# A change to a kernel

A Trainium2 kernel in raw Bass. Each change is traced through the code before it is run; then its result is given, and at the end why.

## The inputs

From the reference program:

~~~python
D_MODEL = 1024
BATCH = 1
SEQ = 256
DEPTH = 2
GRID_W = 64
CTX_LEN = 256
N_EVEN = (DEPTH + 1) // 2
N_ODD = DEPTH // 2
N_MOD = 9
DEEPNORM_ALPHA = (2.0 * DEPTH) ** 0.25
DEEPNORM_BETA = (8.0 * DEPTH) ** -0.25
LN_EPS = 1e-5
RMS_EPS = 1e-6
MACARON_WEIGHT = 0.5
FFN_HIDDEN = ((8 * D_MODEL // 3 + 255) // 256) * 256
HYENA_WIDTH = D_MODEL // 2
HYENA_ORDER = 2
HYENA_FILTERS = HYENA_ORDER - 1
HYENA_PROJ = (HYENA_ORDER + 1) * HYENA_WIDTH
HYENA_BANDS = 16
HYENA_EMB = 1 + 2 * HYENA_BANDS
HYENA_FILTER_HIDDEN = 64
HYENA_FAST_DECAY = 0.3
HYENA_SLOW_DECAY = 1.5
HYENA_TARGET = 1e-2
GLA_WIDTH = D_MODEL - HYENA_WIDTH
GLA_HEADS = 4
GLA_DV = GLA_WIDTH // GLA_HEADS
GLA_DK = GLA_DV // 2
GLA_QK = GLA_HEADS * GLA_DK
GLA_RANK = 16
GLA_TAU = 16.0
GLA_CHUNK = 64
EVEN_SIZES = (HYENA_PROJ, GLA_QK, GLA_QK, GLA_WIDTH, GLA_WIDTH, GLA_RANK, GLA_RANK)
EVEN_IN = HYENA_PROJ + 2 * GLA_QK + 2 * GLA_WIDTH + 2 * GLA_RANK
ATTN_HEAD_DIM = 128
ATTN_KV_HEADS = 2
~~~

The reference program's inputs, by name, type and shape:

~~~text
x: float32 [1, 256, 1024]
c: float32 [1, 1024]
ctx: float32 [1, 256, 1024]
c_ctx: float32 [1024]
ada_w: float32 [2, 1024, 9216]
ada_b: float32 [2, 9216]
ln_g: float32 [2, 3, 1024]
ln_b: float32 [2, 3, 1024]
ffn_w1: float32 [2, 2, 1024, 5632]
ffn_w2: float32 [2, 2, 2816, 1024]
even_w_in: float32 [1, 1024, 3104]
even_w_out: float32 [1, 1024, 1024]
hyena_conv_w: float32 [1, 3, 1536]
hyena_conv_b: float32 [1, 1536]
hyena_f_w1: float32 [1, 33, 64]
hyena_f_b1: float32 [1, 64]
hyena_f_fr1: float32 [1, 64]
hyena_f_w2: float32 [1, 64, 64]
hyena_f_b2: float32 [1, 64]
hyena_f_fr2: float32 [1, 64]
hyena_f_w3: float32 [1, 64, 1024]
hyena_f_b3: float32 [1, 1024]
hyena_skip: float32 [1, 1, 512]
gla_gate_up: float32 [1, 2, 16, 256]
gla_gate_b: float32 [1, 2, 256]
gla_norm_g: float32 [1, 128]
attn_w_in: float32 [1, 1024, 1536]
attn_w_out: float32 [1, 1024, 1024]
attn_q_norm: float32 [1, 128]
attn_k_norm: float32 [1, 128]
~~~

## The kernel

This version passes the check below. Parts that the changes do not touch are left out, as marked.

~~~python
from contextlib import ExitStack
import numpy as np
import concourse.bass as bass
from concourse import mybir
ALU = mybir.AluOpType
ACT = mybir.ActivationFunctionType
F32 = mybir.dt.float32
F32R = mybir.dt.float32r
I32 = mybir.dt.int32
AX_X = mybir.AxisListType.X
P = 128
D = 1024
KC = D // P
# ... lines 14 to 24 left out
HYW = D // 2
# ... lines 26 to 39 left out
RING = 7
HI_RING = 6
AHEAD = 4
UCOL = 1024
# ... lines 44 to 144 left out
def make_plan():
# ... lines 146 to 210 left out
        half, t = divmod(b, 2)
        p.job(("w_used", at + QUARTERS * (half + 1)) if t else ("q_done", half + 1), ("q_read", b + 1))
    p.mark(("kv_late", 0))
    at = p.base[("o_kv", 0)][0]
    p.job(("k_done", 2), ("k_read", 3))
    p.job(("w_used", at + 2), ("k_read", 4))
    p.job(("v_done", 2), ("ov_read", 2))
    p.job(("w_used", at + 4), ("ov_read", 3))
    p.mark(("attn", 0))
    p.job(("p_turned", 2 * QH - 1), ("pt_read", 2 * QH - 1))
    p.job(("p_turned", 2 * QH), ("pt_read", 2 * QH))
    p.job(("attn_o", QH - 1), ("attn_o_read", QH - 1))
    p.job(("attn_o", QH), ("attn_o_read", QH))
    proj("o_out", KC, "z_ready")
# ... lines 225 to 231 stand in the diff
    "silu_ready", "hraw_ready", "hhi_ready", "h_ready",
    "part_done", "mean_bcast", "z_ready", "s1_added", "sq_ready", "s2_added", "stat_sums", "diag_ready", "stat_bcast",
    "norm_step", "centred", "t_ready", "ahi_ready", "am_ready", "ah_ready", "a_ready", "out_ready", "out_stored", "dve_link", "act_link",
    "filter_h", "filter_h_read", "filter_sin", "filter_taps", "taps_read", "taps_mixed", "taps_squared", "squares_added",
    "spectrum", "spectrum_read", "nyquist", "nyquist_read", "tap_norm", "tap_norm_read",
    "low_read", "qk_read", "v_read", "gate_pre", "gate_read", "gate_abs", "gate_ln",
    "gate_rest", "gate_exp", "gla_ops", "hy_mid", "hy_read", "zf_ready", "att_even", "att", "att_read", "att_kept", "att_masked",
    "kst_turned", "kst_read", "ds", "ds_read", "state_ready", "g_read", "o_lower", "o_done", "o_sq",
    "o_scaled", "o_turned", "gla_out", "z_turned", "zt_read",
    "dft", "dft_read", "spec_out", "idft", "idft_read", "cat", "cat_hi", "cat_ready",
    "k_read", "ov_read", "q_done", "q_read", "q_squared", "qr_ready", "k_done", "v_done", "k_squared", "kr_ready",
    "gain_diag", "gain_rows", "rope_made", "q_turned", "qT_read", "k_turned", "kT_read", "scores", "scores_read", "smax",
    "p_ready", "p_turned", "pt_read", "attn_o", "attn_o_read", "attn_hi",
)
def hybrid_trunk(nc, x_t, par_d, w1_d, w2_d, ada_d, ew_d, ev_d, eo_d, ow_d, ov_d, oo_d, gu_d,
                 fw1_d, fw2_d, fw3_d, feats_d, window_d, dft_d, idft_d, bound_d, rope_d, out):
    plan = make_plan()
    NU = len(plan.units)
    with ExitStack() as ctx:
        s = {n: ctx.enter_context(nc.semaphore(n)) for n in SEMAPHORES}
        raw_in = [ctx.enter_context(nc.semaphore(f"raw_in{i}")) for i in range(RING)]
# ... lines 253 to 293 left out
        raw = put("raw", [P, RING, UCOL])
        w_lo = put("w_lo", [P, RING, UCOL], F32R, at=RAW)
        w_hi = put("w_hi", [P, HI_RING, UCOL], F32R)
# ... lines 297 to 309 left out
        spec = put("spec", [P, 5, HYW], at=X + 84 * K)
# ... lines 311 to 314 left out
        window = put("window", [P, 4, HYW], at=X + 24 * K)
# ... lines 316 to 321 left out
        taps = put("taps", [P, 4, HYW], at=X + 42 * K)
# ... lines 323 to 385 left out
        def fbank(i):
            return bank[4 + i % 2]
# ... lines 388 to 397 left out
        def hi_of(n):
            return aside[n][0][:] if n in aside else w_hi[:, hi_at[n] % HI_RING]
        def lo_of(n):
            return aside[n][1][:] if n in aside else w_lo[:, (n - 1) % RING]
# ... lines 402 to 421 left out
        def unit_source(n):
            kind, at, cols = plan.units[n]
            if kind == "w1":
                layer, f, j, g = at
                return w1_d[layer, f, j, g]
# ... lines 427 to 442 left out
            if kind == "o_q":
                half, m = at
                heads = slice(KVH + HALF * half, KVH + HALF * (half + 1))
# ... lines 446 to 454 left out
            return plan.base[(name, 0)][1]
        def first_unit(name):
            return plan.base[(name, 0)][0]
        block = ctx.enter_context(nc.Block())
        @block.sync
        def _(sp):
            pos = [0]
            def load_unit(n):
                cols = plan.units[n][2]
                if n - RING + 1 in aside:
                    sp.wait_ge(s["lo_ready"], n - RING + 1)
                elif n >= RING - 1:
                    sp.wait_ge(s["w_used"], n - RING + 2)
                room = raw[:, n % RING, 0:cols]
# ... lines 469 to 474 stand in the diff
                    pos[0] += 1
            def load_ada(a, p):
                if p >= 2:
                    sp.wait_ge(s["ada_used"], ada_before(a) + p - 1)
                layer, slot = ADA_ORDER[a]
                k, third = divmod(p, 3)
                sp.dma_start(ada[:, p % 2, :], ada_d[layer, slot, k][:, third * THIRD:(third + 1) * THIRD])\
                    .then_inc(ada_in[p % 2], 16)
            def load_first(d):
                if d >= QUEUE:
                    sp.wait_ge(s["first_used"], d - QUEUE + 1)
                room = first[:, d % QUEUE, :]
                if d < GATE_Q:
                    g, q = divmod(d, PAIRS)
                    for kk in range(2):
                        src = ada_d[0, 0, 2 * q + kk].rearrange("p (s c) -> p s c", s=3)
                        sp.dma_start(room.rearrange("p (k s c) -> p k s c", k=2, s=2)[:, kk],
                                     src[:, 0:2, g * 2 * P:(g + 1) * 2 * P]).then_inc(first_in[d % QUEUE], 16)
                else:
                    sp.dma_start(room, ada_d[0, 0, d - GATE_Q][:, 2 * D:3 * D]).then_inc(first_in[d % QUEUE], 16)
            for t, d in ((feats, feats_d), (fw1, fw1_d), (fw2, fw2_d)):
                sp.dma_start(t[:], d).then_inc(s["filter_in"], 16)
            def load_x(g):
                sp.dma_start(hz[:, 2 * g:2 * g + 2, :], x_t[:, 2 * g:2 * g + 2, :]).then_inc(x_in[g], 16)
# ... lines 499 to 510 stand in the diff
            for d in range(GATE_Q, GATE_Q + KC):
                load_first(d)
            for fi, (_, _, _, _, adas) in enumerate(FFNS):
                for half in range(2):
                    a = ADA_ORDER.index(adas[half]) if adas[half] else None
                    n0, _ = plan.base[("w1", fi, half)]
                    steps = ada_steps(a) if a else []
                    for step in range(STEPS):
                        load_to(n0 + 2 * step + RING - 1)
                        if a and step == (1 if a == 1 else 0):
                            if a == 1:
                                sp.wait_ge(s["first_used"], GATE_Q + KC)
                            else:
                                sp.wait_ge(s["ada_turned"], turned_before(a))
                            if a == 3:
                                sp.wait_ge(s["gla_out"], GH)
# ... lines 527 to 532 left out
                if fi == 0 or fi == 2:
                    load_to(plan.base[("w1", fi + 1, 0)][0])
                if fi == 3:
                    load_to(NU)
            for c in range(KC):
                sp.wait_ge(s["out_ready"], c + 1)
                sp.dma_start(out[c * P:(c + 1) * P, :], hz[:, c, 0:SEQ]).then_inc(s["out_stored"], 16)
            sp.wait_ge(s["out_stored"], 16 * KC)
        @block.gpsimd
        def _(pool):
            g = nc.gpsimd
            g.memset(scolp[:], 0.0).then_inc(s["scol_zeroed"], 1)
# ... lines 545 to 550 left out
            def add_squares(m):
                for c, w in z_order(m):
                    if 0 < c < KC - 1:
                        cols = slice(0, T if m < 4 else SEQ) if w is None else slice(w * SEQ, (w + 1) * SEQ)
# ... lines 555 to 583 left out
        def _(act):
            A = nc.scalar
            pos, links = [0], [0]
            act.dma_start(par[:], par_d).then_inc(s["par_in"], 16)
            act.dma_start(fw3[:], fw3_d).then_inc(s["taps_in"], 16)
            def scale_ada(a, p):
                k, third = divmod(p, 3)
                act.wait_ge(ada_in[p % 2], 16 * (ada_loads(a) + p // 2 + 1))
                act.wait_ge(s["silu_c"], 2)
                for w in range(2 if a < 5 else 1):
                    ins = A.activation(acc[:, w, third * THIRD:(third + 1) * THIRD], ada[:, p % 2, :], ACT.Copy,
                                       scale=scol[:, w, k:k + 1])
                ins.then_inc(s["ada_used"], 1)
            def link(ins):
                links[0] += 1
                ins.then_inc(s["act_link"], 1)
                act.wait_ge(s["act_link"], links[0])
            def split_hi(n):
                cols = plan.units[n][2]
                act.wait_ge(raw_in[n % RING], 16 * (n // RING + 1))
                if n in aside:
                    if aside[n][2]:
                        act.wait_ge(s["w_used"], aside[n][2])
                elif hi_at[n] >= HI_RING:
                    act.wait_ge(s["w_used"], ringed[hi_at[n] - HI_RING] + 1)
                A.copy(hi_of(n)[:, 0:cols], raw[:, n % RING, 0:cols]).then_inc(s["hi_ready"], 1)
            def split_to(n):
# ... lines 611 to 616 stand in the diff
                if c >= 2:
                    act.wait_ge(s["a_ready"], c - 1)
                for dst, done in ((a_hi[:, c, :], "ahi_ready"), (tmp_b[:, c % 2, :], "am_ready")):
                    for w in range(2):
                        cols = slice(w * SEQ, (w + 1) * SEQ)
                        ins = A.activation(dst[:, cols], hz[:, c, cols], ACT.Identity,
                                           bias=acol[:, 0, w, 1, c:c + 1], scale=acol[:, 0, w, 0, c:c + 1])
                    ins.then_inc(s[done], 1)
            def apply_norm(m, w, c):
                n = m + 1
                cols = slice(w * SEQ, (w + 1) * SEQ)
                at = input_at(n, w, c)
                if c == 0:
                    act.wait_ge(s["mod_cols"], n)
                act.wait_ge(s["t_ready"], norm_at(m, w, c))
# ... lines 632 to 644 left out
            def square_z(m, c, w=None):
                g0 = w or 0
                cols = slice(0, T if m < 4 else SEQ) if w is None else slice(w * SEQ, (w + 1) * SEQ)
# ... lines 648 to 675 left out
            def ffn(fi):
                nt = FFNS[fi][3]
                def hidden_step(n, m, j):
                    act.wait_ge(s["w_used"], n + 1)
                    A.activation(tmp_a[:, m % 2, 0:nt], jbank(j0 + n - n0)[:, 0:nt], ACT.Silu)\
# ... lines 681 to 685 left out
                    A.copy(h_hi[:, j, 0:nt], tmp_b[:, m % 2, 0:nt]).then_inc(s["hhi_ready"], 1)
# ... lines 687 to 690 left out
                for half in range(2):
                    a = ADA_ORDER.index(FFNS[fi][4][half]) if FFNS[fi][4][half] else None
                    n0, j0 = plan.base[("w1", fi, half)]
                    n1 = plan.base[("w2", fi, half)][0]
                    m0 = (2 * fi + half) * HH
                    split_to(n0 + AHEAD)
                    for j in range(HH):
                        hidden_step(n0 + 2 * j, m0 + j, j)
                    for oc in range(SPLIT_FROM[m] if half else KC):
                        split_to(n1 + 2 * oc + 4)
                        if half == 1 and oc > 0:
                            square_z(m, oc - 1)
                if SPLIT_FROM[m] < KC:
                    square_z(m, SPLIT_FROM[m] - 1)
            def filter_and_slot_0():
                for layer in range(2):
# ... lines 707 to 728 stand in the diff
                    split_to(E_U + e + 4)
                    job_ready(act, first_job("e_qk") + e)
                    A.copy(qk[:, e, :], jbank(first_job("e_qk") + e)[:]).then_inc(s["qk_read"], 1)
                split_to(first_unit("e_v") + 6)
                for e in range(4):
                    j = first_job("gate_pre") + e
                    job_ready(act, j)
                    A.activation(ga[:, e, :], jbank(j)[:], ACT.Abs, bias=pcol("gate_b", e)).then_inc(s["gate_abs"], 1)
                split_to(first_unit("e_hy") + 4)
                act.wait_ge(s["gate_abs"], 4)
                for e in range(4):
                    ins = A.activation(ga[:, e, :], ga[:, e, :], ACT.Exp, scale=-1.0)
                link(ins)
                for e in range(4):
# ... lines 743 to 762 left out
                for h in range(GH):
# ... lines 764 to 767 left out
                    if h == 0:
                        act.wait_ge(s["zf_ready"], YC)
                        for t in range(TC):
                            act.wait_ge(s["kst_turned"], t + 1)
                            A.copy(kstt[:, t].rearrange("p a b c -> p (a b c)"), bank[4 + t][:]).then_inc(s["kst_read"], 1)
                    elif h < 3:
                        for at in range((h - 1) * NCH // 2, h * NCH // 2):
                            j = plan.base[("ds_job", at)]
                            job_ready(act, j)
                            A.copy(ds_of(DS_ORDER[at]).rearrange("p a b c -> p (a b c)"), jbank(j)[:])\
                                .then_inc(s["ds_read"], 1)
                split_to(first_unit("e_out") + 4)
                for t in range(TC):
                    j = first_job("z_turned") + t
                    job_ready(act, j)
                    A.copy(zt[:, t, :], jbank(j)[:]).then_inc(s["zt_read"], 1)
# ... lines 784 to 790 left out
                for h in range(GH):
                    act.wait_ge(s["gla_out"], h + 1)
                    A.copy(a_hi[:, YC + h, :], go[:, h, :]).then_inc(s["cat_hi"], 1)
                act.wait_ge(s["idft"], YC)
                for c in range(YC):
                    act.wait_ge(s["cat"], c + 1)
                    A.copy(a_hi[:, c, :], yt[:, c, :]).then_inc(s["cat_hi"], 1)
# ... lines 798 to 802 left out
            def odd_mixer():
# ... lines 804 to 821 left out
                def take_q(b):
                    half, t = divmod(b, 2)
                    act.wait_ge(s["q_turned"], b + 1)
                    A.copy(qT[:, HALF * half:HALF * (half + 1), t * P:(t + 1) * P],
# ... lines 826 to 839 left out
                A.copy(vo[:, 0:2, :], bank[5][:].rearrange("p (t x) -> p t x", t=2)).then_inc(s["ov_read"], 1)
# ... lines 841 to 847 left out
                A.copy(vo[:, 2, :], jbank(first_job("kv_late") + 2)[:, 0:KVH * HD]).then_inc(s["ov_read"], 1)
                take_q(2)
                take_q(3)
                for g in range(KVH):
                    act.wait_ge(s["k_turned"], g + 1)
                    A.copy(kT[:, g, :], bank[4 + g][:]).then_inc(s["kT_read"], 1)
# ... lines 854 to 860 left out
                def take_o(h):
                    act.wait_ge(s["attn_o"], h + 1)
                    A.copy(a_hi[:, h, 0:SEQ], head_bank(h)[:, 0:SEQ]).then_inc(s["attn_hi"], 1)
# ... lines 864 to 866 left out
                A.copy(vo[:, 3, :], jbank(first_job("kv_late") + 3)[:, 0:KVH * HD]).then_inc(s["ov_read"], 1)
                for i in range(2 * QH):
# ... lines 869 to 876 left out
                    A.copy(pt[:, h % 2, :, qb, :], turn_bank(i)[:].rearrange("p (c q) -> p c q", c=TC))\
# ... lines 878 to 886 left out
            act.wait_ge(s["par_in"], 16)
            act.wait_ge(s["scol_zeroed"], 1)
# ... lines 889 to 910 left out
        def _(dve):
            V = nc.vector
            pos, links = [0], [0]
# ... lines 914 to 917 left out
            def split_lo(n):
                cols = plan.units[n][2]
                dve.wait_ge(s["hi_ready"], n + 1)
# ... lines 921 to 923 left out
                elif n >= 1:
                    dve.wait_ge(s["lo_ready"], n)
                V.tensor_tensor(lo_of(n)[:, 0:cols], raw[:, n % RING, 0:cols],
                                hi_of(n)[:, 0:cols].bitcast(F32), ALU.subtract).then_inc(s["lo_ready"], 1)
            def split_to(n):
                while pos[0] < min(n, NU):
                    split_lo(pos[0])
                    pos[0] += 1
            def add_ada(a, p):
# ... lines 933 to 938 left out
                cols = slice(third * THIRD, (third + 1) * THIRD)
# ... lines 940 to 983 left out
            def sum_z(m, c, j, half=1, group=None):
# ... lines 985 to 993 left out
                for w in ws:
                    cols = slice(w * SEQ, (w + 1) * SEQ)
# ... lines 996 to 1000 left out
                cols = slice(ws[0] * SEQ, (ws[-1] + 1) * SEQ)
# ... lines 1002 to 1045 left out
            def centre(m, w, c):
                cols = slice(w * SEQ, (w + 1) * SEQ)
# ... lines 1048 to 1051 left out
            def scale(m, w, c):
                cols = slice(w * SEQ, (w + 1) * SEQ)
# ... lines 1054 to 1058 left out
            def lower(m, w, c):
                n = m + 1
                cols = slice(w * SEQ, (w + 1) * SEQ)
                at = input_at(n, w, c)
                dve.wait_ge(s["ahi_ready"], at)
                dve.wait_ge(s["am_ready"], at)
                input_free(dve, n, c)
                V.tensor_tensor(a_lo[:, c, cols], tmp_b[:, c // 2 % 2, c % 2 * SEQ:(c % 2 + 1) * SEQ],
                                a_hi[:, c, cols].bitcast(F32), ALU.subtract).then_inc(s["a_ready"], 1)
            def normalise(m, nu, j0):
                first = SPLIT_FROM[m]
                if first < KC:
# ... lines 1071 to 1085 left out
                    lower(m, 0, 0)
                    sum_z(m, KC - 1, j0 + KC - 1, 1, 1)
                    for c in range(3, KC):
# ... lines 1089 to 1093 left out
                        lower(m, 0, c - 2)
                        norm_step(m, 1, at + 2)
                    lower(m, 0, KC - 2)
                    centre(m, 1, 0)
                    lower(m, 0, KC - 1)
                    for c in range(KC):
# ... lines 1100 to 1104 left out
                        if c >= 1:
                            lower(m, 1, c - 1)
                    lower(m, 1, KC - 1)
                else:
# ... lines 1109 to 1115 left out
                    for c in range(KC):
# ... lines 1117 to 1122 left out
                        if m < 5 and c >= 1:
                            lower(m, 0, c - 1)
                    if m < 5:
                        lower(m, 0, KC - 1)
            def ffn(fi):
                _, _, _, nt, adas = FFNS[fi]
                def hidden_step(n, m, j, pieces):
# ... lines 1130 to 1134 left out
                    V.tensor_tensor(tmp_b[:, m % 2, 0:nt], tmp_a[:, m % 2, 0:nt], jbank(j0 + n - n0 + 1)[:, 0:nt],
                                    ALU.mult).then_inc(s["hraw_ready"], 1)
                    dve.wait_ge(s["hhi_ready"], m + 1)
                    V.tensor_tensor(h_lo[:, j, 0:nt], tmp_b[:, m % 2, 0:nt],
                                    h_hi[:, j, 0:nt].bitcast(F32), ALU.subtract).then_inc(s["h_ready"], 1)
# ... lines 1140 to 1142 left out
                for half in range(2):
                    a = ADA_ORDER.index(adas[half]) if adas[half] else None
                    n0, j0 = plan.base[("w1", fi, half)]
# ... lines 1146 to 1151 left out
                    split_to(n0 + AHEAD)
                    for j in range(HH):
                        hidden_step(n0 + 2 * j, m0 + j, j, pieces(j))
# ... lines 1155 to 1175 left out
            def filter_and_slot_0():
                bias0 = mods[:, 0, 0:2 * KC].rearrange("p (s c) -> p s c", s=2)
                def take_sums(g):
                    dve.wait_ge(s["first_sums"], g + 1)
                    if g >= 2:
                        dve.wait_ge(s["first_turned"], g - 1)
                    V.tensor_copy(sums0[:, g % 2, :], bank[7][:, (g % 4) * P:(g % 4 + 1) * P]).then_inc(s["first_read"], 1)
                def take_cols(g):
                    dve.wait_ge(s["first_turned"], g + 1)
                    got = bank[6][:, 8 * g:8 * g + 8].rearrange("p (s c w) -> p s w c", s=2, c=2)
                    for kind in range(2):
                        b = bias0[:, 1 - kind, 2 * g:2 * g + 2].rearrange("p (w c) -> p w c", w=1).to_broadcast([P, 2, 2])
                        ins = V.tensor_tensor(acol[:, 0, :, kind, 2 * g:2 * g + 2], got[:, 1 - kind], b, ALU.add)
                    ins.then_inc(s["first_cols"], 1)
                def lower(c):
                    dve.wait_ge(s["ahi_ready"], c + 1)
                    dve.wait_ge(s["am_ready"], c + 1)
                    V.tensor_tensor(a_lo[:, c, :], tmp_b[:, c % 2, :], a_hi[:, c, :].bitcast(F32),
                                    ALU.subtract).then_inc(s["a_ready"], 1)
                dve.wait_ge(s["par_in"], 16)
                V.tensor_copy(bias0[:, 0], par[:, COL["ada_b"]:COL["ada_b"] + KC])
                link(V.tensor_scalar(bias0[:, 1], par[:, COL["ada_b"] + KC:COL["ada_b"] + 2 * KC], 1.0, None, ALU.add))
                arg, turns, rest = (taps[0:FHID, i, 0:SEQ] for i in range(3))
                for layer in range(2):
                    dve.wait_ge(s["filter_h"], layer + 1)
                    b, fr = (("f_b1", "f_fr1"), ("f_b2", "f_fr2"))[layer]
                    link(V.tensor_scalar(arg, fbank(layer)[0:FHID, 0:SEQ], pcol(b, 0, FHID), pcol(fr, 0, FHID),
                                         ALU.add, ALU.mult))
                    link(V.tensor_scalar(turns, arg, 1.0 / (2.0 * np.pi), ROUND, ALU.mult, ALU.add))
                    link(V.tensor_scalar(turns, turns, ROUND, None, ALU.subtract))
                    link(V.scalar_tensor_tensor(rest, turns, -TWO_PI_HI, arg, ALU.mult, ALU.add))
# ... lines 1207 to 1237 stand in the diff
                dve.wait_ge(s["nyquist"], 1)
                V.tensor_copy(spec[0:1, 4, :], fbank(10)[0:1, :]).then_inc(s["nyquist_read"], 1)
                dve.wait_ge(s["tap_norm"], 1)
                V.tensor_scalar(stat[:, 0, 0:YC], fbank(11)[:, 0:YC], RMS_EPS, None, ALU.add)\
                    .then_inc(s["tap_norm_read"], 1)
                dve.wait_ge(s["tap_norm_read"], 1)
                rsqrt(kscale[:], stat[:, 0, 0:YC], stat[:, 1, 0:YC])
            def take_gate():
                for hh in range(2):
                    dve.wait_ge(s["first_sums"], 5 + hh)
                    V.tensor_copy(sums0[:, hh, :], bank[7][:, hh * P:(hh + 1) * P]).then_inc(s["first_read"], 1)
                bias = par[:, COL["ada_b"] + 2 * KC:COL["ada_b"] + 3 * KC]
                dve.wait_ge(s["first_turned"], 6)
                for hh in range(2):
# ... lines 1252 to 1260 left out
            def even_mixer():
# ... lines 1262 to 1275 left out
                for e in range(4):
                    dve.wait_ge(s["gate_ln"], e + 1)
                    dve.wait_ge(s["gate_read"], e + 1)
                    link(V.tensor_tensor(gm[:, e, :], gm[:, e, :], ga[:, e, :], ALU.subtract))
# ... lines 1280 to 1286 left out
                    V.tensor_tensor(kst[:, e, :].rearrange("p (c t) -> p c t", t=GCH),
                                    by_chunk[:, :, last:last + 1].to_broadcast([P, NCH, GCH]), by_chunk,
                                    ALU.subtract).then_inc(s["gate_rest"], 1)
# ... lines 1290 to 1350 left out
                def spectra(i):
# ... lines 1352 to 1356 left out
                    V.tensor_tensor(prod[:, 0, :], jbank(j)[:], spec[:, r, :], ALU.mult)
                    V.tensor_tensor(prod[:, 1, :], jbank(j)[:], spec[:, 2 + r, :], ALU.mult).then_inc(s["dft_read"], 1)
                    job_ready(dve, j + 1)
                    V.tensor_tensor(prod[:, 2, :], jbank(j + 1)[:], spec[:, 2 + r, :], ALU.mult)
                    V.tensor_tensor(prod[:, 3, :], jbank(j + 1)[:], spec[:, 4 if r == 0 else 1, :], ALU.mult)\
                        .then_inc(s["dft_read"], 1)
                    dve.wait_ge(s["dft_read"], 2 * i + 2)
                    V.tensor_tensor(yspec[0][:, r, w, :], prod[:, 0, :], prod[:, 2, :], ALU.subtract)
# ... lines 1365 to 1394 left out
                def lower_cat(c, at, src):
                    dve.wait_ge(s["cat_hi"], at + 1)
                    V.tensor_tensor(a_lo[:, c, :], src, a_hi[:, c, :].bitcast(F32), ALU.subtract)\
# ... lines 1398 to 1434 left out
            def odd_mixer():
# ... lines 1436 to 1493 left out
                def lower_o(h):
                    dve.wait_ge(s["attn_hi"], h + 1)
                    V.tensor_tensor(a_lo[:, h, 0:SEQ], head_bank(h)[:, 0:SEQ],
                                    a_hi[:, h, 0:SEQ].bitcast(F32), ALU.subtract).then_inc(s["attn_o_read"], 1)
# ... lines 1498 to 1539 left out
        def _(pe):
# ... lines 1541 to 1544 left out
            def w_tile(n, k, width=P):
                return lambda part: (hi_of, lo_of)[part](n)[:, k * width:(k + 1) * width]
# ... lines 1547 to 1549 left out
            def unit_split(n):
                pe.wait_ge(s["lo_ready"], n + 1)
            def project(n, j, nt):
                unit_split(n)
# ... lines 1554 to 1566 left out
            def first_sum(d):
# ... lines 1568 to 1578 left out
                ins.then_inc(s["first_used"], 1)
                if d < GATE_Q and d % PAIRS == PAIRS - 1:
                    pe.wait_ge(s["first_used"], d + 1)
                    pe.sem_inc(s["first_sums"], 1)
            def turn_sums(g):
                pe.wait_ge(s["first_read"], g + 1)
                pe.matmul(bank[6][:, 8 * g:8 * g + 8], sums0[:, g % 2, :],
                          ident[:].rearrange("p (a r) -> p a r", r=32)[:, :, 0:2], start=True, stop=True)\
                    .then_inc(s["first_turned"], 1)
            def norm_sums(m, w):
                cols = slice(w * SEQ, (w + 1) * SEQ)
# ... lines 1590 to 1606 left out
            def norm_spread(m, w):
                cols = slice(w * SEQ, (w + 1) * SEQ)
                pe.wait_ge(s["diag_ready"], 2 * of_group(m, w) + 2)
                pe.matmul(bank[4 + 2 * w][:, 0:SEQ], ones[:], sq[:, 0, cols], start=True, stop=True)                    .then_inc(s["stat_bcast"], 1)
            def last_outputs(m, j0, units, pair, count):
                first = SPLIT_FROM[m]
                tiles = [(c, n, k, i) for c in range(first, KC) for i, (n, k) in enumerate(units(c))]
                for c, n, k, i in tiles:
                    if i == 0:
                        bank_read(pe, j0 + c)
                    if k == 0:
                        unit_split(n)
# ... lines 1619 to 1634 left out
            def first_four(m, n0, j0, ws):
                n = m + 1
                def part(w, k, u, lhs, rhs):
                    return pe.matmul(jbank(j0 + u)[:, w * SEQ:(w + 1) * SEQ], w_tile(n0 + u, k)(lhs),
                                     tokens(A_IN, k, SEQ, w * SEQ)(rhs), start=(k == w == lhs == rhs == 0),
                                     stop=(k == KC - 1 and rhs == 1), skip_group_check=True)
                for w in ws:
                    side = KC - 3 if w == ws[-1] else KC
                    for k in range(side):
                        pe.wait_ge(s["ahi_ready"], input_at(n, w, k))
                        for u in range(4):
                            if w == k == 0:
                                unit_split(n0 + u)
# ... lines 1648 to 1668 left out
            def ffn(fi):
                _, _, _, nt, adas = FFNS[fi]
                n_sub = SUB_OF_FFN[fi]
                for half in range(2):
                    n0, j0 = plan.base[("w1", fi, half)]
# ... lines 1674 to 1676 left out
                    elif half == 0:
                        first_four(n_sub - 1, n0, j0, (0, 1)[:nt // SEQ])
                    else:
                        for u in range(4):
                            bank_read(pe, j0 + u)
                            project(n0 + u, j0 + u, nt)
                    for u in range(4, 2 * HH):
                        bank_read(pe, j0 + u)
                        project(n0 + u, j0 + u, nt)
# ... lines 1686 to 1693 left out
                    for oc in range(SPLIT_FROM[n_sub] if half else KC):
# ... lines 1695 to 1699 left out
                        for i, (n, k) in enumerate(units(oc)):
                            if k == 0:
                                unit_split(n)
                            if oc == 0 and i == HH - 1:
                                pe.wait_ge(s["h_ready"], m0 + HH)
                            ins = split_product(jbank(j1 + oc)[:, 0:nt], w_tile(n, k), tokens(H_IN, i, nt),
                                                i == 0, i == HH - 1)
                            if i in (UW2[0] - 1, HH - 1):
                                ins.then_inc(s["w_used"], 1)
                    if half and SPLIT_FROM[n_sub] < KC:
                        last_outputs(n_sub, j1, units, H_IN, HH)
            def turn_waves():
                pe.wait_ge(s["odd_in"], 16)
                for i in range(4):
                    pe.transpose(bank[6][:, i * P:(i + 1) * P], rope[:, i * P:(i + 1) * P], ident[:])
                pe.wait_ge(s["gain_diag"], 2)
                pe.matmul(bank[5][:, 0:2 * HD], ones[:], gain_diag[:].rearrange("p q d -> p (q d)"), start=True, stop=True)\
                    .then_inc(s["gain_rows"], 1)
# ... lines 1718 to 1728 stand in the diff
                    pe.wait_ge(s["a_ready"], k + 1)
                    for u in range(4):
# ... lines 1731 to 1736 stand in the diff
                            ins = split_product(jbank(j0 + u)[:], w_tile(n0 + u, k), tokens(A_IN, k, T), False, k == KC - 1)
                        ins.then_inc(s["w_used"], 1)
                def tap(i):
                    if i == 0:
                        pe.wait_ge(s["filter_sin"], 2)
                        pe.wait_ge(s["taps_in"], 16)
                    pe.wait_ge(*((s["filter_h_read"], i + 1) if i < 2 else (s["taps_read"], i - 1)))
                    pe.matmul(fbank(2 + i)[:], fh[:, 1, (i % 2) * P:(i % 2 + 1) * P],
                              fw3[:, (i // 2) * HYW:(i // 2 + 1) * HYW], start=True, stop=True)\
# ... lines 1746 to 1753 stand in the diff
                                        start=(b == 0), stop=(b == 1))
                    ins.then_inc(s["spectrum"], 1)
                pe.wait_ge(s["filter_in"], 48)
                pe.wait_ge(s["ones_made"], 4)
                pe.matmul(fbank(0)[0:FHID, 0:SEQ], fw1[:], feats[:], start=True, stop=True).then_inc(s["filter_h"], 1)
                pe.wait_ge(s["silu_c"], 1)
                first_sum(0)
                first_sum(1)
                pe.wait_ge(s["filter_sin"], 1)
                pe.matmul(fbank(1)[0:FHID, 0:SEQ], fw2[:], fh[0:FHID, 0, :], start=True, stop=True)\
                    .then_inc(s["filter_h"], 1)
                first_sum(2)
                first_sum(3)
                turn_sums(0)
                tap(0)
                tap(1)
# ... lines 1770 to 1784 stand in the diff
                for b in range(2):
                    ins = pe.matmul(fbank(10)[0:1, :], dft0[:, b, SEQ:SEQ + 1], tmix[:, b, :],
                                    start=(b == 0), stop=(b == 1))
                ins.then_inc(s["nyquist"], 1)
                pe.wait_ge(s["spectrum_read"], 4)
                pe.wait_ge(s["squares_added"], 3)
                for c in range(YC):
                    ins = pe.matmul(fbank(11)[:, c:c + 1], tsq[:, 0, c * P:(c + 1) * P], ones[:, 0:1],
                                    start=True, stop=True)
                ins.then_inc(s["tap_norm"], 1)
            def gate_of_slot_0():
                pe.wait_ge(s["first_read"], 4)
                for d in range(GATE_Q, GATE_Q + KC):
                    first_sum(d)
                pe.wait_ge(s["first_used"], GATE_Q + KC)
                pe.sem_inc(s["first_sums"], 2)
                pe.wait_ge(s["first_cols"], 4)
                for hh in range(2):
                    turn_sums(4 + hh)
            def even_mixer():
# ... lines 1805 to 1807 left out
                for m in range(4):
                    n = first_unit("e_v") + m
                    unit_split(n)
# ... lines 1811 to 1832 left out
                def chunk_states(at):
# ... lines 1834 to 1836 left out
                    rows = slice(b * GCH, (b + 1) * GCH)
# ... lines 1838 to 1844 left out
                def gla_pair(ta, tb):
                    for phase in range(2):
# ... lines 1847 to 1849 left out
                        for t, top in ((ta, phase), (tb, 1 - phase)):
                            rows = slice(top * GCH, (top + 1) * GCH)
                            for b in range(2):
                                cc = 2 * t + b
                                cols = slice(cc * GCH, (cc + 1) * GCH)
# ... lines 1855 to 1871 left out
                for odd in range(2):
                    if odd:
                        pe.wait_ge(s["att_even"], 1)
                    for t in range(TC):
                        for e in range(odd, 2 * GH, 2):
                            d, h = divmod(e, GH)
                            rows = slice(odd * GDK, (odd + 1) * GDK)
                            for b in range(2):
                                cols = slice((2 * t + b) * GCH, (2 * t + b + 1) * GCH)
# ... lines 1881 to 1942 left out
                n0, j0 = first_unit("e_out"), first_job("e_out")
                ks = [4, 5, 6, 7, 0, 1, 2, 3]
                def four_out(k, u):
                    return split_product(jbank(j0 + u)[:], w_tile(n0 + u, k), tokens(A_IN, k, T), k == ks[0], k == ks[-1])
                for u in range(4):
                    unit_split(n0 + u)
# ... lines 1949 to 1957 left out
                for c in range(4, SPLIT_FROM[1]):
                    bank_read(pe, j0 + c)
                    project(n0 + c, j0 + c, T)
                last_outputs(1, j0, lambda c: [(n0 + c, k) for k in range(KC)], A_IN, KC)
            def odd_mixer():
                NQ, NKV, J_KV = O_U, first_unit("o_kv"), first_job("kv_late")
                def heads(n, k, count):
                    return lambda part: (hi_of, lo_of)[part](n).rearrange("p (h k c) -> p h k c", h=count, c=HD)[:, :, k, :]
                def by_head(x):
                    return x.rearrange("p (h c) -> p h c", c=HD)
                def q_block(half):
                    for k in range(KC):
                        n = NQ + QUARTERS * half + k // 2
                        if k % 2 == 0:
                            unit_split(n)
                        w = heads(n, k % 2, HALF)
                        pe.wait_ge(s["ahi_ready"], input_at(4, 0, k))
                        for t in range(2):
                            at = slice(t * P, (t + 1) * P)
# ... lines 1977 to 1993 left out
                def k_block(dst, t, fresh=False, last=False):
                    for k in range(KC):
                        n = NKV + k // 4
                        if fresh and k % 4 == 0:
                            unit_split(n)
# ... lines 1999 to 2002 left out
                def v_block(dst, t, ks=range(KC), fresh=False, last=False):
                    for k in ks:
                        n = NKV + 2 + k // 4
                        if fresh and k % 4 == 0:
                            unit_split(n)
# ... lines 2008 to 2084 left out
                n0, j0 = first_unit("o_out"), first_job("o_out")
                def out_part(u, heads):
                    for k in heads:
                        pe.wait_ge(s["attn_o_read"], k + 1)
                        ins = split_product(jbank(j0 + u)[:, 0:SEQ], w_tile(n0 + u, k), tokens(A_IN, k, SEQ),
# ... lines 2090 to 2092 left out
                for u in range(3):
                    unit_split(n0 + u)
# ... lines 2095 to 2101 left out
                for c in range(3, KC):
                    bank_read(pe, j0 + c)
                    project(n0 + c, j0 + c, SEQ)
# ... lines 2105 to 2113 left out
def shape_tables():
# ... lines 2115 to 2122 left out
    back = decay.copy()
    back[0, 0] = 0.0
    window = np.stack([decay[0], decay[1], back[0], back[1]], 1)
# ... lines 2126 to 2129 left out
    fwd_sin, inv_sin = sin.copy(), 2.0 * sin
# ... lines 2131 to 2150 left out
    return [np.ascontiguousarray(a, dtype=np.float32) for a in (feats, window, dft, inv, bound, rope)]
def lay_out(i):
    cols = [
        i["ada_b"].reshape(-1, P), i["ln_g"].reshape(-1, P), i["ln_b"].reshape(-1, P),
        i["c"].reshape(-1, P), i["c_ctx"].reshape(-1, P),
        i["hyena_conv_w"].reshape(-1, P), i["hyena_conv_b"].reshape(-1, P), i["hyena_skip"].reshape(-1, P),
        i["gla_gate_b"].reshape(-1, P), i["gla_norm_g"].reshape(-1, P),
        i["attn_q_norm"].reshape(-1, P), i["attn_k_norm"].reshape(-1, P),
# ... lines 2159 to 2181 left out
    feats, window, dft, inv, bound, rope = shape_tables()
    return [x, par, w1, w2, ada, ew, rows(v, 2), chunks(i["even_w_out"][0]),
            chunks(np.concatenate([o[:, QH * HD:(QH + KVH) * HD], o[:, :QH * HD]], 1)),
            rows(o[:, (QH + KVH) * HD:], 4), chunks(i["attn_w_out"][0]), gu,
            i["hyena_f_w1"][0], i["hyena_f_w2"][0], fw3, feats, window, dft, inv, bound, rope]
# ... lines 2187 to 2199 left out
~~~

## The check

Each version is built for the chip and then run in the instruction-level simulator with its race detector on. The run must end, and the outputs must be finite and agree with the reference within bounds. A version can fail by a data race, a semaphore race, a deadlock, NaN or inf, wrong values, a read of memory that it has not written, or a refusal by the build. The simulator fills memory that was never written with NaN and refuses most reads of bytes that still belong to an earlier tile.

## Change 1, to the kernel above

~~~diff
--- before.py
+++ after.py
@@ -225,7 +225,7 @@
     ffn(3)
     return p
 SEMAPHORES = (
-    "par_in", "first_cols", "first_used", "first_sums", "first_read", "first_turned", "scol_zeroed", "filter_in", "taps_in", "window_in", "dft0_in",
+    "par_in", "first_cols", "first_used", "first_sums", "first_read", "first_turned", "scol_zeroed", "first_hi", "first_lo", "filter_in", "taps_in", "window_in", "dft0_in",
     "gla_in", "dft_in", "odd_in", "ones_made", "fold_made", "rst_made", "silu_c",
     "hi_ready", "lo_ready", "w_used",
     "ada_used", "ada_turned", "mods_summed", "mods_read", "mod_cols",
@@ -469,6 +469,10 @@
                 if plan.units[n][0] in ("o_q", "o_k"):
                     room = room.rearrange("p (h x) -> p h x", h=HALF if plan.units[n][0] == "o_q" else KVH)
                 sp.dma_start(room, unit_source(n)).then_inc(raw_in[n % RING], 16)
+            def load_quarter(g):
+                cols = slice(2 * g * P, 2 * (g + 1) * P)
+                sp.dma_start(raw[:, 0:4, cols].rearrange("p (j u) x -> p j u x", u=2),
+                             w1_d[0, 0, 0:2, :, :, cols].rearrange("j u p x -> p j u x")).then_inc(raw_in[g], 16)
             def load_to(n):
                 while pos[0] < min(n, NU):
                     load_unit(pos[0])
@@ -499,12 +503,14 @@
             for d in range(PAIRS):
                 load_first(d)
             load_x(0)
-            load_to(4)
-            sp.dma_start(window[:], window_d).then_inc(s["window_in"], 16)
+            load_quarter(0)
+            pos[0] = 4
+            sp.dma_start(window[:, 0:3, :], window_d[:, 0:3, :]).then_inc(s["window_in"], 16)
             for g in range(1, 4):
                 for d in range(PAIRS * g, PAIRS * (g + 1)):
                     load_first(d)
                 load_x(g)
+                load_quarter(g)
                 if g == 1:
                     sp.dma_start(dft0[:], dft_d).then_inc(s["dft0_in"], 16)
             load_to(RING - 1)
@@ -611,6 +617,15 @@
                 while pos[0] < min(n, NU):
                     split_hi(pos[0])
                     pos[0] += 1
+            def quarter_hi(g):
+                cols = slice(2 * g * P, 2 * (g + 1) * P)
+                act.wait_ge(raw_in[g], 16)
+                ins = A.copy(w_hi[:, 0:4, cols], raw[:, 0:4, cols])
+                if g < 3:
+                    ins.then_inc(s["first_hi"], 1)
+                else:
+                    ins.then_inc(s["hi_ready"], 4)
+                    pos[0] = 4
             def apply_x(c):
                 act.wait_ge(x_in[c // 2], 16)
                 act.wait_ge(s["first_cols"], c // 2 + 1)
@@ -707,22 +722,31 @@
                     act.wait_ge(s["filter_h_read"], layer + 1)
                     act.wait_ge(s["ones_made"], 4)
                     A.activation(fh[0:FHID, layer, :], farg[:, layer, :], ACT.Sin).then_inc(s["filter_sin"], 1)
-                split_to(4)
+                quarter_hi(0)
                 apply_x(0)
                 apply_x(1)
                 for i in range(4):
                     act.wait_ge(s["taps_read"], i + 1)
                     A.activation(tsq[:, i, :], taps[:, i, :], ACT.Square).then_inc(s["taps_squared"], 1)
-                for g in range(1, 4):
-                    apply_x(2 * g)
-                    apply_x(2 * g + 1)
-                    if g == 3:
-                        split_to(RING - 1)
-                    for i in range(*((0, 1), (1, 2), (2, 4))[g - 1]):
-                        act.wait_ge(s["spectrum"], i + 1)
-                        if i == 0:
-                            A.copy(spec[:, 4, :], fbank(6)[:])
-                        A.copy(spec[:, i, :], fbank(6 + i)[:]).then_inc(s["spectrum_read"], 1)
+                def keep_spectrum(i):
+                    act.wait_ge(s["spectrum"], i + 1)
+                    if i == 0:
+                        A.copy(spec[:, 4, :], fbank(6)[:])
+                    A.copy(spec[:, i, :], fbank(6 + i)[:]).then_inc(s["spectrum_read"], 1)
+                quarter_hi(1)
+                apply_x(2)
+                apply_x(3)
+                keep_spectrum(0)
+                keep_spectrum(1)
+                quarter_hi(2)
+                apply_x(4)
+                apply_x(5)
+                keep_spectrum(2)
+                keep_spectrum(3)
+                quarter_hi(3)
+                split_to(RING - 1)
+                apply_x(6)
+                apply_x(7)
                 act.wait_ge(s["squares_added"], 3)
             def even_mixer():
                 for e in range(4):
@@ -1207,31 +1231,51 @@
                     link(V.scalar_tensor_tensor(rest, turns, -TWO_PI_MID, rest, ALU.mult, ALU.add))
                     V.tensor_scalar(farg[:, layer, :], rest, PI_LOW, -PI_LOW, ALU.min, ALU.max)\
                         .then_inc(s["filter_h_read"], 1)
+                def quarter_lo(g):
+                    cols = slice(2 * g * P, 2 * (g + 1) * P)
+                    dve.wait_ge(*((s["first_hi"], g + 1) if g < 3 else (s["hi_ready"], 4)))
+                    for u in range(4):
+                        if u >= 1:
+                            dve.wait_ge(*((s["first_lo"], 4 * g + u) if g < 3 else (s["lo_ready"], u)))
+                        V.tensor_tensor(lo_of(u)[:, cols], raw[:, u, cols], hi_of(u)[:, cols].bitcast(F32),
+                                        ALU.subtract).then_inc(s["first_lo" if g < 3 else "lo_ready"], 1)
+                    if g == 3:
+                        pos[0] = 4
+                def take_taps(i):
+                    dve.wait_ge(s["filter_taps"], i + 1)
+                    V.tensor_tensor(taps[:, i, :], fbank(2 + i)[:], window[:, (0, 1, 2, 1)[i], :], ALU.mult)\
+                        .then_inc(s["taps_read"], 1)
                 take_sums(0)
                 take_cols(0)
-                split_to(4)
+                quarter_lo(0)
+                dve.wait_ge(s["window_in"], 16)
+                take_taps(0)
                 lower(0)
+                take_taps(1)
                 lower(1)
-                def take_taps(i):
-                    dve.wait_ge(s["filter_taps"], i + 1)
-                    V.tensor_tensor(taps[:, i, :], fbank(2 + i)[:], window[:, i, :], ALU.mult)\
-                        .then_inc(s["taps_read"], 1)
-                dve.wait_ge(s["window_in"], 16)
-                for i in range(4):
-                    take_taps(i)
-                take_sums(1)
-                take_cols(1)
+                take_taps(2)
+                take_taps(3)
                 dve.wait_ge(s["taps_read"], 4)
                 for i, op in ((0, ALU.add), (1, ALU.add), (2, ALU.subtract), (3, ALU.subtract)):
                     V.tensor_tensor(tmix[:, i, :], taps[:, i % 2, :], taps[:, 2 + i % 2, :], op)\
                         .then_inc(s["taps_mixed"], 1)
-                for g in range(1, 4):
-                    lower(2 * g)
-                    lower(2 * g + 1)
-                    if g < 3:
-                        take_sums(g + 1)
-                        take_cols(g + 1)
+                quarter_lo(1)
+                take_sums(1)
+                take_cols(1)
+                lower(2)
+                lower(3)
+                take_sums(2)
+                take_cols(2)
+                quarter_lo(2)
+                lower(4)
+                lower(5)
+                quarter_lo(3)
+                split_to(5)
+                take_sums(3)
+                take_cols(3)
                 split_to(RING - 1)
+                lower(6)
+                lower(7)
             def filter_scale():
                 dve.wait_ge(s["spectrum_read"], 4)
                 V.memset(spec[0:1, 2, :], 0.0)
@@ -1718,11 +1762,10 @@
             def filter_and_slot_0():
                 n0, j0 = plan.base[("w1", 0, 0)]
                 def first_chunk(k):
-                    if k == 0:
-                        for u in range(4):
-                            unit_split(n0 + u)
                     pe.wait_ge(s["ahi_ready"], k + 1)
                     for u in range(4):
+                        if k % 2 == 0:
+                            pe.wait_ge(*((s["first_lo"], 2 * k + u + 1) if k < KC - 2 else (s["lo_ready"], u + 1)))
                         for part in range(2):
                             pe.matmul(jbank(j0 + u)[:], w_tile(n0 + u, k)(part), a_hi[:, k, :],
                                       start=(k == part == 0), stop=False)
@@ -1731,6 +1774,7 @@
                         pe.matmul(jbank(j0 + u)[:], w_tile(n0 + u, k)(0), a_lo[:, k, :], start=False, stop=False)
                 def last_chunks():
                     for u in range(4):
+                        unit_split(n0 + u)
                         for k in range(KC - 2, KC):
                             if u == 0:
                                 pe.wait_ge(s["a_ready"], k + 1)
@@ -1746,8 +1790,8 @@
                         .then_inc(s["filter_taps"], 1)
                 def spectrum(i):
                     if i == 0:
-                        pe.wait_ge(s["taps_mixed"], 4)
                         pe.wait_ge(s["dft0_in"], 16)
+                    pe.wait_ge(s["taps_mixed"], 2 * (i // 2) + 2)
                     pe.wait_ge(*((s["taps_read"], i + 3) if i < 2 else (s["spectrum_read"], i - 1)))
                     for b in range(2):
                         ins = pe.matmul(fbank(6 + i)[:], dft0[:, b, i * P:(i + 1) * P], tmix[:, (i // 2) * 2 + b, :],
@@ -1770,15 +1814,24 @@
                 first_chunk(0)
                 tap(2)
                 tap(3)
-                for g in range(1, 4):
+                first_chunk(1)
+                def first_group(g):
                     for d in range(PAIRS * g, PAIRS * (g + 1)):
                         first_sum(d)
-                    first_chunk(2 * g - 1)
-                    turn_sums(g)
-                    for i in range(*((0, 1), (1, 2), (2, 4))[g - 1]):
-                        spectrum(i)
-                    if g < 3:
-                        first_chunk(2 * g)
+                first_group(1)
+                spectrum(0)
+                turn_sums(1)
+                spectrum(1)
+                first_group(2)
+                first_chunk(2)
+                turn_sums(2)
+                first_chunk(3)
+                spectrum(2)
+                spectrum(3)
+                first_group(3)
+                first_chunk(4)
+                turn_sums(3)
+                first_chunk(5)
                 last_chunks()
             def tap_norms():
                 pe.wait_ge(s["spectrum_read"], 3)
~~~

### Trace

1. Hunks, in order.
 - Semaphore names: `first_hi` and `first_lo` are added.
 - SP: `load_quarter(g)` fills columns 256g..256g+255 of raw slots 0..3 and increments `raw_in[g]` by 16.
 - SP order: quarter 0 replaces `load_to(4)`, `pos[0] = 4`, the window loads planes 0..2, and quarters 1..3 follow `load_x(g)`.
 - ACT: `quarter_hi` writes `w_hi[:, 0:4, cols]`. The tail is reordered through `keep_spectrum`.
 - DVE: `quarter_lo` is added, taps use window plane `(0, 1, 2, 1)[i]`, and lower, sums and cols are reordered.
 - PE: `first_chunk` waits by quarter, `last_chunks` gains `unit_split`, `spectrum` waits on `taps_mixed` by pair, and the order changes (banks 4 to 7 and the four job banks).

2. Does the load put the right bytes in place? Unit kind w1 is `w1_d[layer, f, j, g]`, and `hidden_step(n0 + 2 * j, ...)` with `n - n0 + 1` makes units 0..3 equal (j,g) = (0,0),(0,1),(1,0),(1,1). The pattern `"p (j u) x"` with u=2 puts (j,u) in slot 2j+u. `w_tile` reads `k * width` columns, so quarter g is chunks 2g and 2g+1. Both sides are p,2,2,256; dim 0 of the SBUF side is the partition and the last dim is a contiguous 1 KiB, so about 512 runs per side.

3. Do the counts of `raw_in` survive? Units 0..3 formerly gave one 16 each to `raw_in[0..3]`; now each quarter does. `split_hi(7)` wants 32 on `raw_in[0]`, and unit 7's load waits `w_used` ≥ 2, which comes after `quarter_hi(0)` consumed the first 16. Each semaphore has one transfer in flight.

4. The aliasing is the main hazard: `w_lo` shares RAW, and `lo_of(n)` is slot (n-1)%7, so unit 0's lo is in slot 6 and unit 1's in slot 0.
 - g=0: u=0 reads raw slot 0 and writes slot 6. u=1 waits `first_lo` ≥ 1, reads slot 1 and writes slot 0. u=3 waits 3 and writes slot 2.
 - g=2: u=1 waits 9 (4·2+1) after eight earlier increments plus u=0's.
 - g=3: u waits `lo_ready` ≥ u.
 - The ACT read of raw precedes through `first_hi` ≥ g+1, or `hi_ready` ≥ 4.
 - Could quarter g+1's DMA hit a lo already written? Columns 256(g+1).. are disjoint from quarter g in every slot, so no byte is shared.
 - Unit 4's lo writes all of slot 3. `split_lo(4)` waits `lo_ready` ≥ 4, which only the last quarter's u=3 gives; the Trainium skill's VectorE page describes a strict FIFO, so earlier quarters' reads of slot 3 are done.
 - Unit 6's load into slot 6 waits `w_used` ≥ 1, after unit 0's last product.

5. Is `hi_ready` consistent? Quarter 3 adds 4, then `split_hi(4)` and `split_hi(5)` make 5 and 6. `split_lo(4)` waits 5. Is `.then_inc(s["hi_ready"], 4)` on a compute instruction legal? The Trainium skill's overview says compute semaphores step by 1; the language only says they can. The printed passing code uses 2 in `pe.sem_inc(s["first_sums"], 2)`, a standalone increment rather than an instruction's own. No printed check refuses 4, so this remains a risk and not a finding. Slots `w_hi` 0..3 require `hi_at[n] == n` for units 0..3; the lines that build `hi_at` and `aside` are left out.

6. PE waits for weights: `2 * k + u + 1` gives 1..4 at k=0, 5..8 at k=2, 9..12 at k=4, matching four increments per quarter. Odd k follows its even k. Chunks 6 and 7 run in `last_chunks` after `unit_split(n0 + u)`, `lo_ready` ≥ u+1, and quarter 3's hi precedes that lo. Start is set only at k=part=0, the first product in each bank, so sums accumulate correctly.

7. Window plane 3 is no longer loaded. Is it read? `(0, 1, 2, 1)[i]` avoids it. The stack is decay[0], decay[1], back[0], back[1]; back differs from decay only by `back[0, 0] = 0.0`, so back[1] equals decay[1]. Values are unchanged. `take_taps(0)` follows the `window_in` wait.

8. PSUM banks.
 - Bank 4/5: `spectrum(0)` waits `taps_read` 3 (tap 2 read), `spectrum(1)` waits 4, 2 and 3 wait `spectrum_read` 1 and 2. The nyquist product waits 3.
 - `spectrum(0)` and (1) use tmix 0 and 1 with `taps_mixed` ≥ 2; 2 and 3 use tmix 2 and 3 with ≥ 4.
 - Bank 7: could a new group's sums collide with `take_sums`? `first_group(2)` follows `turn_sums(1)`, which waits `first_read` ≥ 2; `first_group(3)` follows `turn_sums(2)`. Closed.
 - Bank 6: `turn_sums(g)` waits for `take_sums(g)`, which DVE runs after `take_cols(g-1)` in every place of the new order.
 - `sums0` reuse: `take_sums(2)` waits `first_turned` ≥ 1, `take_sums(3)` ≥ 2.

9. Deadlock, first part.
 - PE issues tap 0 and tap 1 after `turn_sums(0)`. DVE then does QL0, taps 0, `lower(0)`, taps 1, `lower(1)`.
 - `first_chunk(0)` needs `first_lo` 4, `a_ready` 1: available. Tap 2 needs `taps_read` 1, tap 3 needs 2, `first_chunk(1)` needs `a_ready` 2, all ahead of taps 2 on DVE. Taps 2 and 3 then free DVE to mix.
 - ACT squares need `taps_read` 4, then QH1 needs `raw_in[1]`, behind loads 4..7.

10. Deadlock, middle.
 - DVE: QL1, then sums 1 from `first_group(1)`; cols 1 needs `turn_sums(1)`, after `spectrum(0)`, whose `taps_mixed` 2 is already there and whose `dft0_in` follows quarter 1 on SP.
 - ACT apply 2 and 3 need `first_cols` 2; `lower(2)` and `lower(3)` follow.
 - PE `first_chunk(2)` needs `a_ready` 3, then `turn_sums(2)` needs sums 2: DVE does lower 2 and 3 first, then sums 2, then waits `first_turned` 3. No circle.
 - ACT copies spectra 0 and 1, both issued before `first_group(2)`, then QH2; QL2 follows cols 2.

11. Deadlock, last trip.
 - Apply 4 and 5 need `first_cols` 3; lower 4 and 5 follow. PE does spectra 2 and 3 after `first_chunk(3)` (`a_ready` 4). ACT copies them, then QH3.
 - QL3 needs `hi_ready` 4; `split_to(5)` needs 5, from ACT's split, which waits `raw_in[4]`. SP reaches that after loads 12..15, fed by PE's sums of group 3, which wait on neither DVE split.
 - `turn_sums(3)` follows `first_chunk(4)` (`first_lo` 12, `a_ready` 5): both earlier on DVE. Cols 3 releases apply 6 and 7, then lower 6 and 7, then `last_chunks`. It ends.

12. Remaining: `tmp_b` pairs stay guarded by `a_ready` ≥ c-1 in `apply_x`. Two more names put the listed semaphores near 133, plus the rings. `quarter_hi` is one ACT copy over 4×256 elements in SBUF; `quarter_lo` has two SBUF inputs, both starting at partition 0, so the quadrant warning does not bite.

13. Weighing: no ordering, value or bank fault appears. The riskiest new access is `lo_of(u)` written by quarter over raw slot u-1, closed by `dve.wait_ge(*((s["first_lo"], 4 * g + u) ...))` and the disjoint columns. The increment of 4 on an activation is the remaining doubt, a possible refusal. The forecast is a pass.

Verdict before the run: it passes the check (chance of passing: 84 in 100).

### Result

The version passed the check. It also gave the right result on a Trainium2 chip.

## Why change 1 passed

A near version failed with a semaphore race:

~~~text
SemaphoreRace: Activation (I-1343) waits for semaphore $107 first_w_in >= 16, which can be met by SP (I-168) (incremented it to 16) and also by SP (I-179) (incremented it to 32): on hardware the wait may pass after either.
~~~

From that version to this one:

~~~diff
--- before.py
+++ after.py
@@ -226,5 +226,5 @@
     return p
 SEMAPHORES = (
-    "par_in", "first_cols", "first_used", "first_sums", "first_read", "first_turned", "scol_zeroed", "first_w_in", "first_hi", "first_lo", "filter_in", "taps_in", "window_in", "dft0_in",
+    "par_in", "first_cols", "first_used", "first_sums", "first_read", "first_turned", "scol_zeroed", "first_hi", "first_lo", "filter_in", "taps_in", "window_in", "dft0_in",
     "gla_in", "dft_in", "odd_in", "ones_made", "fold_made", "rst_made", "silu_c",
     "hi_ready", "lo_ready", "w_used",
@@ -473,5 +473,5 @@
                 cols = slice(2 * g * P, 2 * (g + 1) * P)
                 sp.dma_start(raw[:, 0:4, cols].rearrange("p (j u) x -> p j u x", u=2),
-                             w1_d[0, 0, 0:2, :, :, cols].rearrange("j u p x -> p j u x")).then_inc(s["first_w_in"], 16)
+                             w1_d[0, 0, 0:2, :, :, cols].rearrange("j u p x -> p j u x")).then_inc(raw_in[g], 16)
             def load_to(n):
                 while pos[0] < min(n, NU):
@@ -607,5 +607,5 @@
             def split_hi(n):
                 cols = plan.units[n][2]
-                act.wait_ge(raw_in[n % RING], 16 * (n // RING + (n % RING >= 4)))
+                act.wait_ge(raw_in[n % RING], 16 * (n // RING + 1))
                 if n in aside:
                     if aside[n][2]:
@@ -620,5 +620,5 @@
             def quarter_hi(g):
                 cols = slice(2 * g * P, 2 * (g + 1) * P)
-                act.wait_ge(s["first_w_in"], 16 * (g + 1))
+                act.wait_ge(raw_in[g], 16)
                 ins = A.copy(w_hi[:, 0:4, cols], raw[:, 0:4, cols])
                 if g < 3:
~~~

The easiest place to break is the counting of the four quarter loads. SP issues `load_quarter(0)` to `load_quarter(3)`, and no printed SP line waits for ACT's `quarter_hi` between them directly; the message shows that at least two can be in flight together. Each ends in `.then_inc(raw_in[g], 16)` and ACT waits `act.wait_ge(raw_in[g], 16)`, so each wait has one transfer that can meet it.

The near version used `first_w_in` for all four, with the wait `16 * (g + 1)`. The message says that ACT's wait for >= 16 can be met by SP (I-168) or by SP (I-179); these are likely the loads of quarters 0 and 1.

The message gives the rule, and the Trainium skill's DMA page gives the hardware reason: a DMA's 16 increments come from engines that finish independently, so a later load's can fill an earlier load's count. No chip run of the near version is shown.

Reuse of `raw_in[0]` also holds: quarter 0 takes the place of unit 0's 16, so `16 * (n // RING + 1)` still asks 32 for unit 7.

The in-place low parts hold because unit u writes slot u-1 only after the wait `4 * g + u` on `first_lo` (or `lo_ready` >= u at g = 3), and other quarters use other columns.

The trace in hindsight. The forecast was right. Step 3 decided it: one `raw_in` per quarter, and 32 for unit 7.

For step 4, the strict FIFO of VectorE stands on the TensorE and PSUM pages.

Step 11's "fed by PE's sums of group 3" is unsupported: loads 12..15 wait `first_used` >= `d - QUEUE + 1`, and `QUEUE` is not printed.

The counts 1..4, 5..8 and 9..12 on `first_lo` recount correctly. Steps 3 and 5 rest on left-out lines for `aside` and `hi_at`.

The result settles step 5's doubt: the build accepted `then_inc(s["hi_ready"], 4)` on an ACT copy, and the chip run gave the right result with it.

To carry over. When loads are regrouped so that several DMAs may be in flight, check that each increment a wait does not count is ordered after that wait or after the increments that it counts, and that a reused ring semaphore still totals what its later waits expect.
